# A change to a kernel

A Trainium2 kernel in Tile. Each change is traced through the code before it is run; then its result is given, and at the end why.

## The inputs

From the reference program:

~~~python
D_MODEL = 1024
BATCH = 1
SEQ = 512
DEPTH = 2
HEAD_DIM = 64
A_HEADS = 4
A_CONFIGS = ((128, 1), (512, 4), (2048, 16))
A_ROPE_DIMS = HEAD_DIM // 4
ROPE_THETA = 500000.0
B_Q_HEADS = 8
B_KV_HEADS = 2
B_AXIAL_THETA = 10000.0
C_HEADS = 4
C_ROWS_MAX = 8
C_COLS = 16
GRID_W = 64
Q_BLOCK = 128
D_FF = 4 * D_MODEL
A_WIDTH = A_HEADS * HEAD_DIM
B_Q_WIDTH = B_Q_HEADS * HEAD_DIM
B_KV_WIDTH = B_KV_HEADS * HEAD_DIM
C_WIDTH = C_HEADS * HEAD_DIM
N_BRANCHES = 3
QKV_COLS = 3 * A_WIDTH + B_Q_WIDTH + 2 * B_KV_WIDTH + 3 * C_WIDTH
IN_COLS = QKV_COLS + N_BRANCHES * D_MODEL
DEEPNORM_ALPHA = (2 * DEPTH) ** 0.25
DEEPNORM_BETA = (8 * DEPTH) ** -0.25
LN_EPS = 1e-5
RMS_EPS = 1e-6
NEG_INF = -1e30
kernel_name = "hybrid_dilated_axial_neighbourhood_encoder"
_drawn_inputs = setup_inputs
def setup_inputs(seed: int = 0) -> dict:
    key = jax.random.key(seed)
    ks = jax.random.split(key, 16)
    f32 = jnp.float32
    def normal(k, shape, scale):
        return jax.random.normal(k, shape, f32) * scale
    x = normal(ks[0], (BATCH, SEQ, D_MODEL), 1.0)
    w_in = normal(ks[1], (DEPTH, D_MODEL, IN_COLS), D_MODEL ** -0.5)
    b_gate = normal(ks[2], (DEPTH, N_BRANCHES * D_MODEL), 0.02)
    q_norm_b = 1.0 + normal(ks[3], (DEPTH, HEAD_DIM), 0.02)
    k_norm_b = 1.0 + normal(ks[4], (DEPTH, HEAD_DIM), 0.02)
    rpb_c = normal(ks[5], (DEPTH, C_HEADS, 2 * C_ROWS_MAX - 1, 2 * C_COLS - 1), 0.1)
    w_branch_a = normal(ks[6], (DEPTH, A_WIDTH, D_MODEL), A_WIDTH ** -0.5 * DEEPNORM_BETA)
    w_branch_b = normal(ks[7], (DEPTH, B_Q_WIDTH, D_MODEL), B_Q_WIDTH ** -0.5 * DEEPNORM_BETA)
    w_branch_c = normal(ks[8], (DEPTH, C_WIDTH, D_MODEL), C_WIDTH ** -0.5 * DEEPNORM_BETA)
    w_out = normal(ks[9], (DEPTH, D_MODEL, D_MODEL), D_MODEL ** -0.5 * DEEPNORM_BETA)
    ln1_g = 1.0 + normal(ks[10], (DEPTH, D_MODEL), 0.02)
    ln1_b = normal(ks[11], (DEPTH, D_MODEL), 0.02)
    w_up = normal(ks[12], (DEPTH, D_MODEL, D_FF), D_MODEL ** -0.5)
    w_down = normal(ks[13], (DEPTH, D_FF, D_MODEL), D_FF ** -0.5 * DEEPNORM_BETA)
    ln2_g = 1.0 + normal(ks[14], (DEPTH, D_MODEL), 0.02)
    ln2_b = normal(ks[15], (DEPTH, D_MODEL), 0.02)
    return {"x": x, "w_in": w_in, "b_gate": b_gate, "q_norm_b": q_norm_b,
            "k_norm_b": k_norm_b, "rpb_c": rpb_c, "w_branch_a": w_branch_a,
            "w_branch_b": w_branch_b, "w_branch_c": w_branch_c, "w_out": w_out,
            "ln1_g": ln1_g, "ln1_b": ln1_b, "w_up": w_up, "w_down": w_down,
            "ln2_g": ln2_g, "ln2_b": ln2_b}
def setup_inputs(seed=0):
    import zlib
    import numpy as np
    out = dict(_drawn_inputs(seed))
    spreads = {}
    factors = {'b_gate': 8.0, 'q_norm_b': 8.0, 'k_norm_b': 8.0, 'rpb_c': 8.0, 'w_branch_b': 2.82}
    for name, (base, spread) in spreads.items():
        noise = np.random.default_rng([zlib.crc32(name.encode()), seed]).standard_normal(out[name].shape)
        drawn = base * np.exp(spread * noise) if base else spread * noise
        out[name] = __import__('jax').numpy.asarray(drawn.astype(out[name].dtype))
    for name, factor in factors.items():
        out[name] = (out[name] * factor).astype(out[name].dtype)
    return out
~~~

## The kernel

This version passes the check below.

~~~python
from collections import deque
from contextlib import ExitStack, nullcontext
import numpy as np
import concourse.bass as bass
import concourse.tile as tile
from concourse import mybir
from concourse._compat import with_exitstack
from concourse.masks import make_identity
F32 = mybir.dt.float32
F32R = mybir.dt.float32r
AF = mybir.ActivationFunctionType
ALU = mybir.AluOpType
AX = mybir.AxisListType
P = 128
L = 2
S = 512
D = 1024
FF = 4096
KB = D // P
TB = S // P
HD = 64
GRID_W = 64
ROWS = S // GRID_W
CC = 16
RAWS = 2
AHEAD = 4
FIRST = [1, 1, 0, 0, 0, 0]
SQ = 32
NEG = -1e30
ALPHA = (2 * L) ** 0.25
LN_EPS = 1e-5
RMS_EPS = 1e-6
SCALE = HD ** -0.5
A_CONFIGS = ((128, 1), (512, 4), (2048, 16))
C_KEYS = {0: (0, 2), 1: (0, 3), 2: (1, 4), 3: (2, 4)}
C_OFF = {0: 0, 1: 256, 2: 640, 3: 1024}
C_WID = 1280
LINE = 16
class Split:
    def __init__(self, hi, lo):
        self.hi, self.lo = hi, lo
    def __getitem__(self, i):
        return Split(self.hi[i], self.lo[i])
    def map(self, f):
        return Split(f(self.hi), f(self.lo))
class Work:
    def __init__(self):
        self.queue = deque()
        self.owed = 0.0
    def add(self, *generators):
        self.queue.extend(generators)
    def step(self):
        try:
            return next(self.queue[0])
        except StopIteration:
            self.queue.popleft()
            return 0
    def pump(self, cost):
        self.owed += cost
        while self.queue and self.owed > 0:
            c = self.step()
            if c is None:
                break
            self.owed -= c
        self.owed = min(self.owed, 0.0)
    def finish(self, generator):
        while generator in self.queue:
            if self.step() is None:
                raise RuntimeError("blocked")
    def flush(self):
        while self.queue:
            if self.step() is None:
                raise RuntimeError("blocked")
class Chores:
    def __init__(self):
        self.queue = []
        self.turn = 0
    def add(self, generator):
        self.queue.append([generator, 0])
    def step(self, waits):
        for c in self.queue:
            if waits and c[1] > self.turn:
                continue
            try:
                n = next(c[0])
            except StopIteration:
                self.queue.remove(c)
                return True
            if n is not None:
                c[1] = self.turn + n
                return True
        return False
    def pump(self):
        self.turn += 1
        self.step(True)
        if len(self.queue) > 2:
            self.step(True)
    def flush(self):
        while self.queue:
            if not self.step(False):
                raise RuntimeError("blocked")
@with_exitstack
def encoder(ctx: ExitStack, tc: tile.TileContext, x, x_t, w_qkv, w_c, w_gate, b_gate, qn, kn, rpb,
            w_ba, w_bb, w_bc, w_out, ln1_g, ln1_b, w_up, w_down, ln2_g, ln2_b,
            mask_a, rope_a, rope_b, out):
    nc = tc.nc
    const = ctx.enter_context(tc.tile_pool(name="const", bufs=1))
    wts = ctx.enter_context(tc.tile_pool(name="wts", bufs=1))
    glob = ctx.enter_context(tc.tile_pool(name="glob", bufs=1))
    dram = ctx.enter_context(tc.tile_pool(name="dram", bufs=1, space=bass.MemoryType.DRAM))
    edge = ctx.enter_context(tc.tile_pool(name="edge", bufs=1, side="right"))
    edge.tile([P, LINE // 2], F32, name="edge")
    psum = ctx.enter_context(tc.tile_pool(name="psum", bufs=8, space=bass.MemoryType.PSUM))
    def bank(name):
        return psum.tile([P, 512], F32, tag="ps", name=name)
    def f32(ap):
        return ap.bitcast(F32)
    ident = const.tile([P, P], F32, name="ident")
    make_identity(nc, ident)
    nhalf = const.tile([P, 16], F32, name="nhalf")
    nc.vector.memset(nhalf, -0.5)
    def mm3(ps, lhs, rhs, start, stop):
        nc.tensor.matmul(ps, lhs.hi, rhs.hi, start=start, stop=False)
        nc.tensor.matmul(ps, lhs.hi, rhs.lo, start=False, stop=False)
        nc.tensor.matmul(ps, lhs.lo, rhs.hi, start=False, stop=stop)
    extra = [None]
    def cuts(i):
        return [slice(0, 512), slice(512, 1024)] if i < 2 else [slice(None)]
    class Stream:
        def __init__(self):
            self.todo, self.issued, self.ready = deque(), deque(), deque()
            self.used = [0, 0]
            self.turn, self.burst = 0, 1
            self.split_count = self.issue_count = 0
        def plan(self, srcs, more=None):
            more = more or [0] * len(srcs)
            self.todo.extend(zip(srcs, more))
        def split(self):
            raw, more, _ = self.issued.popleft()
            pool = extra[0] if more else wts
            self.used[more] += 1
            hi = pool.tile([P, 1024], F32R, tag="whi", name="whi", bufs=AHEAD)
            lo = pool.tile([P, 1024], F32R, tag="wlo", name="wlo", bufs=AHEAD)
            for s in cuts(self.split_count):
                nc.scalar.activation(hi[:, s], raw[:, s], AF.Copy)
                nc.vector.tensor_tensor(lo[:, s], raw[:, s], f32(hi[:, s]), op=ALU.subtract)
            self.split_count += 1
            w = Split(hi, lo)
            w.more = more
            self.ready.append(w)
        def issue(self):
            while self.todo and len(self.issued) < RAWS:
                src, more = self.todo.popleft()
                raw = wts.tile([P, 1024], F32, tag="raw", name="raw", bufs=RAWS)
                for s in cuts(self.issue_count):
                    nc.sync.dma_start(raw[:, s], src[:, s])
                self.issue_count += 1
                self.issued.append((raw, more, self.turn))
        def advance(self):
            self.turn += 1
            n = self.burst
            while n and self.issued and self.issued[0][2] < self.turn:
                more = self.issued[0][1]
                if self.used[more] == AHEAD:
                    break
                self.split()
                n -= 1
            self.issue()
        def take(self, k):
            if not self.ready:
                self.issue()
                self.split()
            w = self.ready.popleft()
            self.advance()
            v = w.map(lambda t: t.rearrange("p (k n) -> p k n", k=k))
            v.more = w.more
            return v
        def free(self, w):
            self.used[w.more] -= 1
    stream = Stream()
    def split_psum(dst, ps, scale=None):
        if scale is None:
            nc.scalar.activation(dst.hi, ps, AF.Copy)
            nc.vector.tensor_tensor(dst.lo, ps, f32(dst.hi), op=ALU.subtract)
        else:
            nc.scalar.activation(dst.hi, ps, AF.Copy, scale=scale)
            nc.vector.scalar_tensor_tensor(dst.lo, ps, scale, f32(dst.hi), op0=ALU.mult, op1=ALU.subtract)
    xT = Split(glob.tile([P, TB, KB, P], F32R, name="xTh"), glob.tile([P, TB, KB, P], F32R, name="xTl"))
    def transpose_in(tb, row):
        for g in range(2):
            ps = bank("pst")
            for j in range(4):
                k = 4 * g + j
                nc.tensor.transpose(ps[:, j * P:(j + 1) * P], row[:, k * P:(k + 1) * P], ident)
            split_psum(xT[:, tb, 4 * g:4 * g + 4], ps.rearrange("p (a b) -> p a b", a=4))
    def load_x(pool, src):
        xs = []
        for tb in range(TB):
            t = pool.tile([P, D], F32, tag=f"x{tb}", name="x")
            nc.sync.dma_start(t, src[tb * P:(tb + 1) * P, :])
            xs.append(t)
        return xs
    def add_stats(pool, z, ps, n, scale, st):
        s = slice(n * 512, (n + 1) * 512)
        nc.vector.scalar_tensor_tensor(z[:, s], z[:, s], scale, ps, op0=ALU.mult, op1=ALU.add)
        if st is not None:
            nc.vector.bn_stats(st[:, n], z[:, s])
    def layer_norm(pool, z, st, gb, after=None):
        mv = pool.tile([P, LINE], F32, tag="mv", name="mv", bufs=4)[:, :2]
        nc.vector.bn_aggr(mv, st.rearrange("p a b -> p (a b)"))
        ve = pool.tile([P, LINE], F32, tag="ve", name="ve", bufs=4)[:, :2]
        nc.vector.tensor_scalar(ve[:, :1], mv[:, 1:2], LN_EPS, None, op0=ALU.add)
        nc.gpsimd.tensor_tensor(ve[:, 1:], ve[:, :1], nhalf[:, :1], op=ALU.pow)
        nc.vector.scalar_tensor_tensor(z, z, mv[:, 0:1], gb[:, 0], op0=ALU.subtract, op1=ALU.mult)
        for s in (slice(0, 512), slice(512, 1024)):
            nc.vector.scalar_tensor_tensor(z[:, s], z[:, s], ve[:, 1:], gb[:, 1, s], op0=ALU.mult, op1=ALU.add)
            if after:
                after(s)
    def stats_tile(pool):
        return pool.tile([P, LINE], F32, tag="st", name="st", bufs=4)[:, :12].rearrange("p (a b) -> p a b", a=2)
    def load_gb(pool, g, b):
        t = pool.tile([P, 2, D], F32, tag="gb", name="gb", bufs=1)
        for i, v in enumerate((g, b)):
            nc.sync.dma_start(t[:, i], bass.AP(tensor=v.tensor, offset=v.offset, ap=[[0, P], [1, D]]))
        return t
    ropea = const.tile([P, 2, TB, 16], F32, name="ropea")
    ropeb = const.tile([P, 2, TB, HD], F32, name="ropeb")
    def by_columns(t):
        return t.rearrange("p (r q c) -> p q r c", r=ROWS, q=TB, c=CC)
    def blocks(t):
        return t.rearrange("p (q r c) -> p q r c", r=ROWS, q=TB, c=CC)
    def as_is(t):
        return t
    def attention(l, keep, qk, open_heads):
        work = Work()
        V, raws = {}, {}
        flags = set()
        chores = Chores()
        def value_tile():
            return pool.tile([P, TB, 2, 2 * HD], F32R, tag="v", name="v", bufs=3)
        def put_value(v, ps):
            split_psum(Split(v[..., :HD], v[..., HD:]), ps)
        def raw_tile(name, n):
            raws[name] = qk.tile([P, TB, n], F32, tag="rw", name="rw", bufs=1)
        def project(n, evac, cost, before=None, order=None):
            per = 1024 // n
            nw = KB // per
            w, ps = [], {}
            order = order or [(tb, i) for tb in range(TB) for i in range(nw)]
            for tb, i in order:
                if before:
                    before(tb, i)
                while len(w) <= i:
                    w.append(stream.take(per))
                if i == 0:
                    ps[tb] = bank("psq")[:, :n]
                for j in range(per):
                    k = i * per + j
                    mm3(ps[tb], xT[:, tb, k], w[i][:, j], k == 0, k == KB - 1)
                    yield cost
                if tb == TB - 1:
                    stream.free(w[i])
                if i == nw - 1:
                    evac(tb, ps[tb])
        def a_qk(tb, ps):
            if tb == 0:
                raw_tile("a", 512)
            nc.scalar.activation(raws["a"][:, tb], ps, AF.Copy)
            v = raws["a"][:, tb].rearrange("p (h d) -> p h d", d=HD)
            x1 = v[:, :, 0:16]
            t1 = qk.tile([P, 8, 16], F32, tag="ra1", name="ra1", bufs=1)
            t2 = qk.tile([P, 8, 16], F32, tag="ra2", name="ra2", bufs=1)
            cos = ropea[:, 0, tb][:, None, :].to_broadcast([P, 8, 16])
            s0 = ropea[:, 1, tb, 0:8][:, None, :].to_broadcast([P, 8, 8])
            s1 = ropea[:, 1, tb, 8:16][:, None, :].to_broadcast([P, 8, 8])
            nc.vector.tensor_tensor(t1, x1, cos, op=ALU.mult)
            nc.vector.tensor_tensor(t2[:, :, 0:8], v[:, :, 8:16], s0, op=ALU.mult)
            nc.vector.tensor_tensor(t2[:, :, 8:16], v[:, :, 0:8], s1, op=ALU.mult)
            nc.vector.tensor_tensor(x1, t1, t2, op=ALU.add)
        def a_v(tb, ps):
            if tb == 0:
                V["a"] = [value_tile(), value_tile()]
            for i in range(2):
                put_value(V["a"][i][:, tb], ps[:, i * P:(i + 1) * P].rearrange("p (h d) -> p h d", d=HD))
        def b_kv(tb, ps):
            if tb == 0:
                assert "a1" in flags
                raw_tile("b", 640)
                V["b"] = value_tile()
            nc.scalar.activation(raws["b"][:, tb, 512:], ps[:, :P], AF.Copy)
            put_value(V["b"][:, tb], ps[:, P:].rearrange("p (h d) -> p h d", d=HD))
        def b_q(tb, ps):
            nc.scalar.activation(raws["b"][:, tb, :512], ps, AF.Copy)
            chores.add(norm_rotate(tb))
        def norm_rotate(tb):
            raw = raws["b"][:, tb]
            r = raw.rearrange("p (h d) -> p h d", d=HD)
            sq = pool.tile([P, 10, HD], F32, tag="sq", name="sq", bufs=2)
            nc.scalar.activation(sq, r, AF.Square)
            cs = pool.tile([P, 2, 2, HD], F32, tag="cs", name="cs", bufs=1)
            nc.vector.tensor_tensor(cs, gqk, ropeb[:, :, tb][:, None].to_broadcast([P, 2, 2, HD]), op=ALU.mult)
            yield 1
            ss = pool.tile([P, 2, LINE], F32, tag="ss", name="ss", bufs=2)[:, :, :10]
            nc.vector.tensor_reduce(ss[:, 0], sq, axis=AX.X, op=ALU.add)
            nc.vector.tensor_scalar(ss[:, 0], ss[:, 0], 1.0 / HD, RMS_EPS, op0=ALU.mult, op1=ALU.add)
            nc.gpsimd.tensor_tensor(ss[:, 1], ss[:, 0], nhalf[:, :10], op=ALU.pow)
            yield 2
            nc.vector.tensor_tensor(r, r, ss[:, 1][:, :, None].to_broadcast([P, 10, HD]), op=ALU.mult)
            t2 = pool.tile([P, 10, HD], F32, tag="sq", name="t2", bufs=2)
            spans = ((0, 8), (8, 10))
            for i, (h0, h1) in enumerate(spans):
                r4, t4 = (t[:, h0:h1].rearrange("p h (a b d) -> p h a b d", a=2, b=2) for t in (r, t2))
                sin = cs[:, i, 1].rearrange("p (a b d) -> p a b d", a=2, b=2)
                for b in range(2):
                    nc.gpsimd.tensor_tensor(t4[:, :, :, b], r4[:, :, :, 1 - b],
                                            sin[:, None, :, b].to_broadcast([P, h1 - h0, 2, 16]), op=ALU.mult)
            yield 2
            for i, (h0, h1) in enumerate(spans):
                nc.vector.tensor_tensor(r[:, h0:h1], r[:, h0:h1],
                                        cs[:, i, 0][:, None, :].to_broadcast([P, h1 - h0, HD]), op=ALU.mult)
            nc.vector.tensor_tensor(r, r, t2, op=ALU.add)
            if tb == TB - 1:
                flags.add("b")
        def wide(out, name):
            w = stream.take(KB)
            ps = bank(name)
            out.append(ps)
            for k in range(KB):
                mm3(ps, w[:, k], xT[:, :, k], k == 0, k == KB - 1)
                yield 1
            stream.free(w)
        c_rows = {}
        def c_project(m):
            got = []
            yield from wide(got, "psc")
            c_rows[m] = keep.tile([P, S], F32, tag="t", name="ct", bufs=2)
            nc.scalar.activation(blocks(c_rows[m]), by_columns(got[0]), AF.Copy)
        def c_values(m):
            while m == 0 and "a" not in flags or m == 1 and ("a", 1) not in oT:
                yield None
            V["c", m] = value_tile()
            ps = bank("psv")
            for tb in range(TB):
                nc.tensor.transpose(ps[:, tb * P:(tb + 1) * P], c_rows[m][:, tb * P:(tb + 1) * P], ident)
            put_value(V["c", m], ps.rearrange("p (t h d) -> p t h d", t=TB, d=HD))
            yield 0.5
        pairs = {}
        def transposed(raw, col):
            ps = bank("psk")
            for tb in range(TB):
                nc.tensor.transpose(ps[:, tb * P:(tb + 1) * P], raw[:, tb, col:col + P], ident)
            return ps
        def head_k(ps, h, src=as_is, dst=as_is):
            k = Split(pool.tile([P, S], F32R, tag="kh", name="kh", bufs=3),
                      pool.tile([P, S], F32R, tag="kl", name="kl", bufs=3))
            own = slice(h * HD, (h + 1) * HD)
            for i in (h, 1 - h):
                to = slice(i * HD, (i + 1) * HD)
                nc.scalar.activation(dst(k.hi[to]), src(ps[own]), AF.Copy)
                nc.vector.tensor_tensor(dst(k.lo[to]), src(ps[own]), dst(f32(k.hi[own])), op=ALU.subtract)
            return k
        def head_q(ps, h, src=as_is, dst=as_is):
            q = pool.tile([P, S], F32R, tag="qs", name="qs", bufs=3)
            own, other = (slice(i * HD, (i + 1) * HD) for i in (h, 1 - h))
            nc.scalar.activation(dst(q[own]), src(ps[own]), AF.Copy, scale=SCALE)
            cut = [slice(None)] if src is as_is else [(slice(None), i) for i in range(TB)]
            for i in cut:
                nc.vector.scalar_tensor_tensor(dst(q[other])[i], src(ps[own])[i], SCALE, dst(f32(q[own]))[i],
                                               op0=ALU.mult, op1=ALU.subtract)
            return q
        def c_pair(m):
            got = []
            yield from wide(got, "psc")
            yield from wide(got, "psc")
            chores.add(prepare("c", m, *got, (by_columns, blocks)))
            yield 1
        def prepare(name, m, qt, kt, how=()):
            while name == "c" and ("ac", "ca")[m] not in flags:
                yield None
            ks, qs = [], []
            for i in range(2):
                if kt is not None:
                    ks.append(head_k(kt, i, *how))
                    yield 1
            for i in range(2):
                qs.append(head_q(qt, i, *how))
            if name == "b":
                if kt is not None:
                    pairs["kb"] = ks
                ks = [pairs["kb"][m // 2]] * 2
            pairs[name, m] = ks, qs
            yield 1
        def make_pair(name, m):
            kt = None
            if name == "a":
                qt, kt = transposed(raws["a"], m * P), transposed(raws["a"], 256 + m * P)
            else:
                if m == 0:
                    kt = transposed(raws["b"], 512)
                qt = transposed(raws["b"], m * P)
            flags.add(f"{name}{m}")
            return prepare(name, m, qt, kt)
        bias = {}
        def load_bias(h):
            bias[h] = pool.tile([P, C_WID], F32, tag="bias", name="bias", bufs=2)
            nc.sync.dma_start(bias[h], rpb[l, h])
        def keys_of(name, qb):
            return C_KEYS[qb] if name == "c" else (0, TB)
        def scores(name, h, qb):
            ks, qs = pairs[name, h // 2]
            q, k = qs[h % 2], ks[h % 2]
            k0, k1 = keys_of(name, qb)
            n = (k1 - k0) * P
            ps = bank("pss")[:, :n]
            nc.tensor.matmul(ps, q[:, qb * P:(qb + 1) * P], k.hi[:, k0 * P:k1 * P], start=True, stop=False)
            nc.tensor.matmul(ps, q[:, qb * P:(qb + 1) * P], k.lo[:, k0 * P:k1 * P], start=False, stop=True)
            p = pool.tile([P, S], F32, tag="p", name="p", bufs=3)[:, :n]
            st = pool.tile([P, LINE], F32, tag="stat", name="stat", bufs=4)
            if name == "b":
                s = ps
                nc.vector.tensor_reduce(st[:, 1:2], ps, axis=AX.X, op=ALU.max, negate=True)
                sign = 1.0
            else:
                s = p
                add = maska[:, (3 - qb) * P:(3 - qb) * P + S] if name == "a" else bias[h][:, C_OFF[qb]:C_OFF[qb] + n]
                nc.vector.tensor_tensor_reduce(s, ps, add, -1.0, 3e38, ALU.add, ALU.min, st[:, 1:2])
                sign = -1.0
            nc.scalar.activation(p, s, AF.Exp, bias=st[:, 1:2], scale=sign, accum_out=st[:, 2:3])
            def normalize():
                nc.vector.reciprocal(st[:, 3:4], st[:, 2:3])
                nc.gpsimd.tensor_scalar(p, p, st[:, 3:4], 1.0, op0=ALU.mult, op1=ALU.mult)
            return p, normalize
        squares, parts = {}, {}
        def turn(name, h, qb, p):
            if qb == 0:
                n = len(squares)
                sq = pool.tile([P, 4, TB, TB, SQ], F32, tag=f"tx{n % 3}", name="tx", bufs=1)
                squares[name, h] = n, sq
                for kb in range(TB):
                    q0, q1 = keys_of(name, kb)
                    for a, b in ((0, q0), (q1, TB)):
                        if a < b:
                            nc.gpsimd.memset(sq[:, :, kb, a:b], 0.0)
            k0, k1 = keys_of(name, qb)
            nc.vector.transpose(squares[name, h][1][:, :, k0:k1, qb].rearrange("p j k b -> p k j b"),
                                p.rearrange("p (k j a) -> p k j a", j=4, a=SQ))
        def gather(name, h, queues):
            n, sq = squares[name, h]
            lo = pool.tile([P, 4, TB, P], F32R, tag=f"ptl{n % 2}", name="ptl", bufs=1)
            parts[name, h] = Split(None, lo)
            for m in range(16):
                i, j = m % 4, m // 4
                queues[m % len(queues)].dma_start(f32(lo)[j * SQ:(j + 1) * SQ, i],
                                                  sq[i * SQ:(i + 1) * SQ, j].rearrange("a k q b -> a k (q b)"))
        def chosen(t, q0, q1):
            return t.rearrange("p i (q b) -> p i q b", q=TB)[:, :, q0:q1]
        def settle(name, h, kbs, engines=(nc.gpsimd, nc.gpsimd)):
            pt = parts[name, h]
            if pt.hi is None:
                pt.hi = pool.tile([P, 4, TB, P], F32R, tag=f"tx{squares[name, h][0] % 3}", name="pth", bufs=1)
            for kb in kbs:
                q = keys_of(name, kb)
                hi, lo = chosen(pt.hi[:, :, kb], *q), chosen(pt.lo[:, :, kb], *q)
                nc.scalar.activation(hi, f32(lo), AF.Copy)
                engines[kb % 2].tensor_tensor(lo, f32(lo), f32(hi), op=ALU.subtract)
        oT = {}
        def values(name, h):
            v = {"a": lambda: V["a"][h // 2][:, :, h % 2], "b": lambda: V["b"][:, :, h // 4],
                 "c": lambda: V["c", h // 2][:, :, h % 2]}[name]()
            pt = parts.pop((name, h))
            po = bank("pso")
            order = (1, 2, 0, 3) if name == "c" else range(TB)
            for i, kb in enumerate(order):
                q0, q1 = keys_of(name, kb)
                to = chosen(po.rearrange("p (i r) -> p i r", i=4), q0, q1)
                for n, part in enumerate((pt.hi, pt.lo)):
                    nc.tensor.matmul(to, v[:, kb], chosen(part[:, :, kb], q0, q1), start=(i, n) == (0, 0),
                                     stop=(i, n) == (TB - 1, 1), skip_group_check=True)
            half = (h % 2) * HD
            if half == 0:
                oT["part"] = pool.tile([P, S], F32, tag="of", name="of", bufs=1)
            of = oT["part"]
            dst, a, b = of[half:half + HD], po[:HD], po[HD:]
            if name == "c":
                to = dst.rearrange("p (i r q c) -> p i r q c", i=4, r=2, q=TB)
                cut = [(lambda t, r=r: t.rearrange("p (i q r c) -> p i r q c", i=4, q=TB, r=2)[:, :, r], to[:, :, r])
                       for r in range(2)]
            else:
                cut = [(lambda t: t.rearrange("p (i q b) -> p i q b", i=4, q=TB), dst.rearrange("p (q i b) -> p i q b", q=TB, i=4))]
            for f, to in cut:
                nc.scalar.activation(to, f(a), AF.Copy)
                nc.vector.tensor_tensor(to, to, f(b), op=ALU.add)
            if half:
                m = h // 2
                slot = {"a": (0, 1), "c": (2, 3), "b": (4, 0, 1, 2)}[name][m]
                o = Split(keep.tile([P, S], F32R, tag=f"oh{slot}", name="oh", bufs=1),
                          keep.tile([P, S], F32R, tag=f"ol{slot}", name="ol", bufs=1))
                split_psum(o, of)
                oT[name, m] = o
        merged = [None] * KB
        def gate(br, m, out):
            got = []
            yield from wide(got, "psg")
            j = br * KB + m
            nc.scalar.activation(out, got[0], AF.Tanh, bias=hb[:, j:j + 1], scale=0.5)
        def gates_a(ms):
            for m in ms:
                merged[m] = keep.tile([P, S], F32, tag=f"mg{m}", name="mg", bufs=1)
                yield from gate(0, m, merged[m])
        wbr = {}
        def branch(name, m, t):
            nk = 4 if name == "b" else 2
            per = 8 // nk
            if m % per == 0:
                wbr[name] = stream.take(8)
            w = wbr[name]
            ps = bank("psb")
            for k in range(nk):
                mm3(ps, w[:, (m % per) * nk + k], oT[name, k], k == 0, k == nk - 1)
                yield 1
            if m % per == per - 1:
                stream.free(w)
            nc.vector.scalar_tensor_tensor(t, t, 1.0, ps, op0=ALU.add, op1=ALU.mult)
        def branch_a():
            for m in range(KB):
                yield from branch("a", m, merged[m])
        def half_gate(name, m):
            t = keep.tile([P, S], F32, tag="t", name="t", bufs=2)
            yield from gate({"b": 1, "c": 2}[name], m, t)
            return t
        def gated(name, m, t=None):
            if t is None:
                t = yield from half_gate(name, m)
            yield from branch(name, m, t)
            nc.gpsimd.tensor_tensor(merged[m], merged[m], t, op=ALU.add)
        def branch_c():
            ts = []
            for m in range(KB + 1):
                if m < KB:
                    ts.append((yield from half_gate("c", m)))
                if m:
                    while ("c", 1) not in oT:
                        yield None
                    yield from gated("c", m - 1, ts[m - 1])
        g = lambda br, ms: [w_gate[l, br * KB + m] for m in ms]
        stream.plan(g(0, (0, 1)) + [w_qkv[l, i] for i in (10, 11)])
        stream.plan([w_c[l, i] for i in (0, 2, 4, 1, 3)])
        stream.plan([w_qkv[l, i] for i in (6, 7, 8, 9)] + [w_c[l, 5]])
        stream.plan(g(0, range(2, 8)) + [w_ba[l, 0], w_ba[l, 1]])
        for m in range(KB):
            stream.plan(g(2, [m]) + ([w_bc[l, m // 4]] if m in (1, 5) else []))
        cp = [c_pair(0), c_pair(1)]
        bq = project(512, b_q, 1)
        def before(tb, i):
            if l == 0:
                if i == 0 and tb < 2:
                    late.popleft()()
                if (tb, i) in ((0, 3), (1, 3)):
                    late.popleft()()
            elif i == 0 and tb in (1, 2):
                late.popleft()()
        order = None
        if l == 0:
            order = [(tb, i) for i in range(4) for tb in range(2)] + [(tb, i) for tb in (2, 3) for i in range(4)]
        work.add(project(512, a_qk, 1, before, order))
        with tc.manual_schedule() if l == 0 else nullcontext():
            work.flush()
        pool = open_heads()
        hb = keep.tile([P, 4 * KB], F32, tag="hb", name="hb")[:, :3 * KB]
        nc.sync.dma_start(hb, b_gate[l])
        nc.vector.tensor_scalar(hb, hb, 0.5, None, op0=ALU.mult)
        gqk = pool.tile([P, 2, 2, HD], F32, tag="gqk", name="gqk", bufs=1)
        for i, w in enumerate((qn, kn)):
            nc.sync.dma_start(gqk[:, i], bass.AP(tensor=w.tensor, offset=w[l].offset, ap=[[0, P], [HD, 2], [1, HD]]))
        if l == 0:
            nc.sync.dma_start(ropeb, rope_b)
        maska = pool.tile([P, 3 * P + S], F32, tag="bias", name="maska", bufs=2)
        nc.sync.dma_start(maska, mask_a)
        work.add(project(256, a_v, 0.5))
        work.pump(4)
        chores.add(make_pair("a", 0))
        while chores.queue:
            chores.pump()
            work.pump(2)
        work.flush()
        load_bias(0)
        work.add(gates_a((0, 1)), project(256, b_kv, 0.5), cp[0], c_project(0), cp[1], c_values(0), bq,
                 c_project(1), gates_a((2,)), c_values(1), gates_a(range(3, 8)), branch_a(), branch_c())
        slots = [(name, h, qb) for name, n in (("a", 4), ("c", 4), ("b", 8)) for h in range(n) for qb in range(TB)]
        rate = {"a": 2.1, "c": 2.75, "b": 1.5}
        def need(key):
            if key[:2] == ("c", 0) or key[:2] == ("c", 2):
                work.finish(cp[key[1] // 2])
            if key == ("b", 0):
                work.finish(bq)
            if key[1] % 2 == 0 and (key[0], key[1] // 2) not in pairs:
                if key == ("b", 0) and "b0" not in flags:
                    chores.flush()
                    chores.add(make_pair("b", 0))
                chores.flush()
        probs = deque()
        def ahead(i):
            if i < len(slots):
                nxt = slots[i]
                if nxt[2] == 0:
                    need(nxt[:2])
                p, normalize = scores(*nxt)
                probs.append(p)
                if nxt[2] == TB - 1:
                    flags.add(nxt[0] + "abcdefgh"[nxt[1]])
                return normalize
            return lambda: None
        ahead(0)()
        ahead(1)()
        for i, (name, h, qb) in enumerate(slots):
            normalize = ahead(i + 2)
            chores.pump()
            work.pump(rate[name])
            normalize()
            turn(name, h, qb, probs.popleft())
            if qb == TB - 1:
                gather(name, h, (nc.sync,) if i < len(slots) - 1 else (nc.sync, nc.scalar))
                if i > TB:
                    settle(*slots[i - TB][:2], (0, 1))
            if qb in (0, 1) and i >= 2 * TB:
                at = slots[i - 2 * TB][:2]
                if qb == 0:
                    settle(*at, (2, 3))
                else:
                    values(*at)
                    if at == ("a", 1):
                        flags.add("a")
            if name == "a" and h == 1 and qb == 0:
                chores.add(make_pair("a", 1))
            if qb == 2 and (name, h) in (("a", 3), ("c", 0), ("c", 1)):
                load_bias(1 if name == "a" else h + 2)
            if "b" in flags and "cc" in flags and "b0" not in flags:
                chores.add(make_pair("b", 0))
            if name == "b" and h % 2 == 1 and h < 7 and qb == 0:
                chores.add(make_pair("b", h // 2 + 1))
            chores.pump()
            work.pump(rate[name])
        work.flush()
        stream.plan(g(1, (0, 1)) + [w_bb[l, 0]])
        stream.plan([a for m in range(2, KB) for a in g(1, [m]) + ([w_bb[l, m // 2]] if m % 2 else [])])
        def drain(gen):
            while True:
                try:
                    next(gen)
                except StopIteration as e:
                    return e.value
        def tail():
            a, b = slots[-1 - TB][:2], slots[-1][:2]
            settle(*a, (2, 3))
            ts = [drain(half_gate("b", 0))]
            values(*a)
            settle(*b, range(TB), (nc.vector, nc.gpsimd))
            ts.append(drain(half_gate("b", 1)))
            values(*b)
            for m in range(KB):
                drain(gated("b", m, ts[m]))
                if m + 2 < KB:
                    ts.append(drain(half_gate("b", m + 2)))
                yield merged[m]
        return tail
    def token_major(lhs, n_k, half_done, done, between=None):
        ps = [[bank("psd") for _ in range(2)] for _ in range(TB)]
        held = []
        def step(k, w, tb, n):
            mm3(ps[tb][n], lhs[k][:, tb * P:(tb + 1) * P], w[:, n], k == 0, k == n_k - 1)
        for k in range(n_k):
            w = stream.take(2)
            if k < n_k - 4:
                for tb in range(TB):
                    for n in range(2):
                        step(k, w, tb, n)
                stream.free(w)
            else:
                held.append((k, w))
        for tb in range(TB):
            for n in range(2):
                for k, w in held:
                    step(k, w, tb, n)
                half_done(tb, n, ps[tb][n])
                if n == 0 and between:
                    between(tb)
            done(tb)
        for k, w in held:
            stream.free(w)
    late = deque()
    x_dram = x
    right = ExitStack()
    xp = right.enter_context(tc.tile_pool(name="x", bufs=1, side="right", reuse_waits="tile"))
    extra[0] = right.enter_context(tc.tile_pool(name="early", bufs=1, side="right", reuse_waits="tile"))
    stream.plan([w_qkv[0, i] for i in range(6)], FIRST)
    def split_x(tb, t, cut):
        for s in cut:
            nc.scalar.activation(xT.hi[:, tb, s], t[:, s], AF.Copy)
            nc.vector.tensor_tensor(xT.lo[:, tb, s], t[:, s], f32(xT.hi[:, tb, s]), op=ALU.subtract)
    for tb in range(TB):
        t = xp.tile([P, KB, P], F32, tag=f"x{tb}", name="xt")
        cut = [slice(0, 4), slice(4, 8)] if tb == 0 else [slice(0, 8)]
        for s in cut:
            nc.sync.dma_start(t[:, s], x_t[tb, :, s])
        late.append(lambda tb=tb, t=t, cut=cut: split_x(tb, t, cut))
        if tb == 0:
            stream.issue()
    nc.sync.dma_start(ropea, rope_a)
    for l in range(L):
        with ExitStack() as left:
            def pool(stack, name, side="left"):
                return stack.enter_context(tc.tile_pool(name=f"{name}{l}", bufs=1, side=side, reuse_waits="tile"))
            keep = pool(left, "keep")
            with ExitStack() as inner:
                def open_heads():
                    right.close()
                    return pool(inner, "heads")
                tail = attention(l, keep, pool(inner, "qk"), open_heads)()
                sums = [next(tail)]
            xp = pool(right, "x", "right")
            extra[0] = pool(right, "wts", "right")
            stream.plan([w_out[l, k] for k in range(KB)], [0, 1] * 4)
            for half in range(2):
                stream.plan([w_up[l, half * 16 + m] for m in range(16)], [0, 1] * 8)
                stream.plan([w_down[l, half * 16 + m] for m in range(16)], [0, 1] * 8)
            if l < L - 1:
                stream.plan([w_qkv[l + 1, i] for i in range(6)], FIRST)
            with ExitStack() as inner:
                mix = pool(inner, "mix", "right")
                gb = load_gb(mix, ln1_g[l], ln1_b[l])
                xs = load_x(xp, x_dram)
                mg = []
                for m in range(KB):
                    if m:
                        sums.append(next(tail))
                    t = Split(mix.tile([P, S], F32R, tag=f"mh{m}", name="mh"),
                              mix.tile([P, S], F32R, tag=f"ml{m}", name="ml"))
                    split_psum(t, sums[m], scale=0.5)
                    mg.append(t)
                left.close()
                st = [stats_tile(mix) for _ in range(TB)]
                def half_done(tb, n, ps):
                    add_stats(mix, xs[tb], ps, n, ALPHA, st[tb])
                def done(tb):
                    layer_norm(mix, xs[tb], st[tb], gb)
                    late.append(lambda: transpose_in(tb, xs[tb]))
                def between(tb):
                    if tb > 1:
                        late.popleft()()
                stream.burst = 2
                token_major(mg, KB, half_done, done, between)
                stream.burst = 1
            mlp = pool(left, "mlp")
            gb = load_gb(mlp, ln2_g[l], ln2_b[l])
            if l < L - 1:
                x_dram = dram.tile([S, D], F32, name="x_dram")
            for half in range(2):
                hid = []
                def hidden(m, ps):
                    r = mlp.tile([P, S], F32, tag="r", name="r", bufs=2)
                    nc.scalar.activation(r, ps, AF.Relu)
                    nc.vector.tensor_tensor(r, r, r, op=ALU.mult)
                    t = Split(mlp.tile([P, S], F32R, tag=f"hh{m}", name="hh"),
                              mlp.tile([P, S], F32R, tag=f"hl{m}", name="hl"))
                    split_psum(t, r)
                    hid.append(t)
                for m0 in range(0, 16, 4):
                    cut = [(0, 2), (2, 4)] if half == 0 and m0 == 0 else [(0, 4)]
                    ws, ps = [], []
                    for a, b in cut:
                        for i in range(4):
                            if a == 0:
                                ws.append(stream.take(KB))
                                ps.append(bank("psu"))
                            for k in range(KB):
                                mm3(ps[i][:, a * P:b * P], ws[i][:, k], xT[:, a:b, k], k == 0, k == KB - 1)
                            if b == TB:
                                stream.free(ws[i])
                                hidden(m0 + i, ps[i])
                            elif i in (0, 2):
                                late.popleft()()
                st = [stats_tile(mlp) for _ in range(TB)]
                def half_done(tb, n, ps):
                    add_stats(mlp, xs[tb], ps, n, 1.0 if half else ALPHA, st[tb] if half else None)
                def done(tb):
                    if not half:
                        return
                    z = xs[tb]
                    dst = (out if l == L - 1 else x_dram)[tb * P:(tb + 1) * P, :]
                    layer_norm(mlp, z, st[tb], gb, lambda s: nc.sync.dma_start(dst[:, s], z[:, s]))
                    if l < L - 1:
                        late.append(lambda: transpose_in(tb, z))
                def between(tb):
                    if half and l < L - 1 and tb > 1:
                        late.popleft()()
                stream.burst = 1 + half
                token_major(hid, 16, half_done, done, between)
                stream.burst = 1
    right.close()
def _tables():
    pos = np.arange(S)
    d = np.arange(3 * P + S)[None, :] - 3 * P - np.arange(P)[:, None]
    count = np.zeros(d.shape)
    for window, dil in A_CONFIGS:
        radius = window // (2 * dil)
        count += (d % dil == 0) & (np.abs(d) <= radius * dil)
    mask_a = np.where(count > 0, np.log(np.maximum(count, 1)), NEG).astype(np.float32)
    def angles(p, half, theta):
        inv = np.float32(theta) ** (-np.arange(half, dtype=np.float32) / np.float32(half))
        return (p.astype(np.float32)[:, None] * inv.astype(np.float32)[None, :]).astype(np.float32)
    def table(*angs):
        cos = np.concatenate([np.concatenate([np.cos(a)] * 2, -1) for a in angs], -1)
        sin = np.concatenate([np.concatenate([-np.sin(a), np.sin(a)], -1) for a in angs], -1)
        t = np.stack([cos, sin]).astype(np.float32)
        return np.ascontiguousarray(t.reshape(2, TB, P, -1).transpose(2, 0, 1, 3))
    rope_a = table(angles(pos, 8, 500000.0))
    rope_b = table(angles(pos // GRID_W, 16, 10000.0), angles(pos % GRID_W, 16, 10000.0))
    q = np.arange(TB)[:, None, None]
    c = (q * CC + np.arange(CC)[None, None, :])
    r = np.arange(ROWS)[None, :, None]
    cq = np.broadcast_to(c, (TB, ROWS, CC)).reshape(TB, P)
    rq = np.broadcast_to(r, (TB, ROWS, CC)).reshape(TB, P)
    c0 = np.clip(cq - CC // 2, 0, GRID_W - CC)
    idx = []
    for qb in range(TB):
        k0, k1 = C_KEYS[qb]
        ck, rk = cq[k0:k1].reshape(-1), rq[k0:k1].reshape(-1)
        ok = (ck[None] >= c0[qb][:, None]) & (ck[None] < c0[qb][:, None] + CC)
        at = (rk[None] - rq[qb][:, None] + 7) * 31 + np.clip(ck[None] - cq[qb][:, None] + 15, 0, 30)
        idx.append(np.where(ok, at, 15 * 31))
    return mask_a, rope_a, rope_b, np.concatenate(idx, -1)
def _by_features(w, n):
    k, m = w.shape
    return w.reshape(k // P, P, m // n, n).transpose(2, 1, 0, 3).reshape(m // n, P, -1)
def _by_rows(w, n):
    k = w.shape[0]
    per = 1024 // n
    return w.reshape(k // P // per, per, P, n).transpose(0, 2, 1, 3).reshape(-1, P, 1024)
def _swap(g):
    return np.stack([g, g.reshape(-1, 2, 2, 16)[:, :, ::-1].reshape(g.shape)], 1)
def kernel(x, w_in, b_gate, q_norm_b, k_norm_b, rpb_c, w_branch_a, w_branch_b, w_branch_c, w_out,
           ln1_g, ln1_b, w_up, w_down, ln2_g, ln2_b):
    import concourse.bacc as bacc
    from concourse.bass_utils import run_bass_kernel_spmd
    given = {k: np.asarray(v) for k, v in locals().items() if k not in ("bacc", "run_bass_kernel_spmd")}
    w_in = given["w_in"]
    mask_a, rope_a, rope_b, idx = _tables()
    cuts = {"a_qk": (0, 512), "a_v": (512, 768), "b_q": (768, 1280), "b_kv": (1280, 1536)}
    flat = given["rpb_c"].reshape(L, 4, -1)
    flat = np.concatenate([flat, np.full((L, 4, 1), NEG, flat.dtype)], -1)
    def branch(w):
        k = w.shape[0]
        m = 8 // (k // P)
        return w.reshape(k // P, P, 8 // m, m, P).transpose(2, 1, 3, 0, 4).reshape(-1, P, 1024)
    arrays = {
        "x": given["x"].reshape(S, D),
        "x_t": given["x"].reshape(TB, P, KB, P).transpose(0, 3, 2, 1),
        "w_qkv": np.stack([np.concatenate([_by_rows(w[:, a:b], b - a) for a, b in cuts.values()]) for w in w_in]),
        "w_c": np.stack([_by_features(w[:, 1536:2304], P) for w in w_in]),
        "w_gate": np.stack([_by_features(w[:, 2304:], P) for w in w_in]),
        "b_gate": given["b_gate"].reshape(L, 24, P).transpose(0, 2, 1),
        "qn": _swap(given["q_norm_b"]),
        "kn": _swap(given["k_norm_b"]),
        "rpb": flat[:, :, idx],
        "w_ba": np.stack([branch(w) for w in given["w_branch_a"]]),
        "w_bb": np.stack([branch(w) for w in given["w_branch_b"]]),
        "w_bc": np.stack([branch(w) for w in given["w_branch_c"]]),
        "w_out": given["w_out"].reshape(L, KB, P, D),
        "ln1_g": given["ln1_g"], "ln1_b": given["ln1_b"],
        "w_up": np.stack([_by_features(w, P) for w in given["w_up"]]),
        "w_down": given["w_down"].reshape(L, FF // P, P, D),
        "ln2_g": given["ln2_g"], "ln2_b": given["ln2_b"],
        "mask_a": mask_a, "rope_a": rope_a, "rope_b": rope_b,
    }
    arrays = {f"in_{k}": np.ascontiguousarray(v) for k, v in arrays.items()}
    nc = bacc.Bacc("TRN2", target_bir_lowering=False, num_devices=1, dynamic_dma_scratch_size=1024)
    args = [nc.dram_tensor(k, v.shape, mybir.dt.from_np(v.dtype), kind="ExternalInput").ap() for k, v in arrays.items()]
    args.append(nc.dram_tensor("out", (S, D), F32, kind="ExternalOutput").ap())
    with tile.TileContext(nc) as tc:
        encoder(tc, *args)
    r = run_bass_kernel_spmd(nc, [arrays], core_ids=[0])
    return r.results[0]["out"].reshape(1, S, D)
~~~

## The check

Each version is built for the chip and then run in the instruction-level simulator with its race detector on. The run must end, and the outputs must be finite and agree with the reference within bounds. A version can fail by a data race, a semaphore race, a deadlock, NaN or inf, wrong values, a read of memory that it has not written, or a refusal by the build. The simulator fills memory that was never written with NaN and refuses most reads of bytes that still belong to an earlier tile. Tile gives a tile its slot at its first write; tiles of one tag take their slots in the order in which the code first writes them, while other ready work may be reordered; a deadlock over slots is found when the kernel is built.

## Change 1, to the kernel above

~~~diff
--- before.py
+++ after.py
@@ -131,6 +131,7 @@
             self.todo, self.issued, self.ready = deque(), deque(), deque()
             self.used = [0, 0]
             self.turn, self.burst = 0, 1
+            self.lead = False
             self.split_count = self.issue_count = 0
         def plan(self, srcs, more=None):
             more = more or [0] * len(srcs)
@@ -159,13 +160,16 @@
         def advance(self):
             self.turn += 1
             n = self.burst
+            if self.lead:
+                self.issue()
             while n and self.issued and self.issued[0][2] < self.turn:
                 more = self.issued[0][1]
                 if self.used[more] == AHEAD:
                     break
                 self.split()
                 n -= 1
-            self.issue()
+            if not self.lead:
+                self.issue()
         def take(self, k):
             if not self.ready:
                 self.issue()
@@ -610,37 +614,37 @@
                     flags.add(nxt[0] + "abcdefgh"[nxt[1]])
                 return normalize
             return lambda: None
-        ahead(0)()
-        ahead(1)()
-        for i, (name, h, qb) in enumerate(slots):
-            normalize = ahead(i + 2)
-            chores.pump()
-            work.pump(rate[name])
-            normalize()
-            turn(name, h, qb, probs.popleft())
-            if qb == TB - 1:
-                gather(name, h, (nc.sync,) if i < len(slots) - 1 else (nc.sync, nc.scalar))
-                if i > TB:
-                    settle(*slots[i - TB][:2], (0, 1))
-            if qb in (0, 1) and i >= 2 * TB:
-                at = slots[i - 2 * TB][:2]
-                if qb == 0:
-                    settle(*at, (2, 3))
-                else:
-                    values(*at)
-                    if at == ("a", 1):
-                        flags.add("a")
-            if name == "a" and h == 1 and qb == 0:
-                chores.add(make_pair("a", 1))
-            if qb == 2 and (name, h) in (("a", 3), ("c", 0), ("c", 1)):
-                load_bias(1 if name == "a" else h + 2)
-            if "b" in flags and "cc" in flags and "b0" not in flags:
-                chores.add(make_pair("b", 0))
-            if name == "b" and h % 2 == 1 and h < 7 and qb == 0:
-                chores.add(make_pair("b", h // 2 + 1))
-            chores.pump()
-            work.pump(rate[name])
-        work.flush()
+        stream.lead = True
+        with tc.manual_schedule():
+            ahead(0)()
+            ahead(1)()
+            for i, (name, h, qb) in enumerate(slots):
+                normalize = ahead(i + 2)
+                chores.pump()
+                work.pump(rate[name])
+                normalize()
+                turn(name, h, qb, probs.popleft())
+                if qb == TB - 1:
+                    gather(name, h, (nc.sync,) if i < len(slots) - 1 else (nc.sync, nc.scalar))
+                if qb < TB - 1 and i >= 2 * TB:
+                    at = slots[i - 2 * TB][:2]
+                    if qb < 2:
+                        settle(*at, ((0, 1), (2, 3))[qb])
+                    else:
+                        values(*at)
+                        if at == ("a", 1):
+                            flags.add("a")
+                if name == "a" and h == 1 and qb == 0:
+                    chores.add(make_pair("a", 1))
+                if qb == 2 and (name, h) in (("a", 3), ("c", 0), ("c", 1)):
+                    load_bias(1 if name == "a" else h + 2)
+                if "b" in flags and "cc" in flags and "b0" not in flags:
+                    chores.add(make_pair("b", 0))
+                if name == "b" and h % 2 == 1 and h < 7 and qb == 0:
+                    chores.add(make_pair("b", h // 2 + 1))
+                chores.pump()
+                work.pump(rate[name])
+            work.flush()
         stream.plan(g(1, (0, 1)) + [w_bb[l, 0]])
         stream.plan([a for m in range(2, KB) for a in g(1, [m]) + ([w_bb[l, m // 2]] if m % 2 else [])])
         def drain(gen):
@@ -651,17 +655,21 @@
                     return e.value
         def tail():
             a, b = slots[-1 - TB][:2], slots[-1][:2]
-            settle(*a, (2, 3))
-            ts = [drain(half_gate("b", 0))]
-            values(*a)
-            settle(*b, range(TB), (nc.vector, nc.gpsimd))
-            ts.append(drain(half_gate("b", 1)))
-            values(*b)
+            ts = []
+            with tc.manual_schedule():
+                settle(*a, range(TB))
+                ts.append(drain(half_gate("b", 0)))
+                values(*a)
+                settle(*b, range(TB), (nc.vector, nc.gpsimd))
+                ts.append(drain(half_gate("b", 1)))
+                values(*b)
             for m in range(KB):
-                drain(gated("b", m, ts[m]))
-                if m + 2 < KB:
-                    ts.append(drain(half_gate("b", m + 2)))
+                with tc.manual_schedule():
+                    drain(gated("b", m, ts[m]))
+                    if m + 2 < KB:
+                        ts.append(drain(half_gate("b", m + 2)))
                 yield merged[m]
+            stream.lead = False
         return tail
     def token_major(lhs, n_k, half_done, done, between=None):
         ps = [[bank("psd") for _ in range(2)] for _ in range(TB)]
~~~

### Trace

1. The diff in order.
 - `Stream.__init__`: new flag `lead`.
 - `advance`: with `lead`, `issue()` runs before the splits; tags `raw` (2), `whi`/`wlo` (4).
 - Main loop: `stream.lead = True`, then everything from `ahead(0)()` to `work.flush()` goes under `tc.manual_schedule()`, including what `chores` and `work` emit.
 - `settle` moves: parts (0, 1) from qb 3 of the next head to qb 0 two heads on, (2, 3) to qb 1, `values` to qb 2; tags `tx0..2`, `ptl0..1`, `of`, `oh*`, `ol*`, PSUM `ps`.
 - `tail`: `settle(*a, range(TB))`, manual blocks, and `stream.lead = False` after the last yield.

2. `lead`. In steady state one raw is issued: `issue()` makes two, the older is split, one remains. The third raw reuses the slot of one whose split was emitted an advance earlier. Can `issued[0]` be empty? The loop tests `self.issued`. Can `take` split with four weights held? `wide` frees its one, `project(512)` holds four and frees them before the next take, and a branch holds one beside a gate's one. No overcommit appears.

3. `stream.lead = False`. The caller does `sums = [next(tail)]` and then seven `next(tail)`: eight resumes for eight yields. The line after the loop is never reached, so `lead` stays True through the MLP and layer 1. Does that alter data? It only permutes issue and split; FIFO order of `todo`, `issued`, `ready` is unchanged. `token_major` holds four weights as 2+2 across the two pools. Harmless to values.

4. Moved settle. Head n is gathered at its qb 3 into `ptl{n%2}`; it is settled at qb 0 and 1 of head n+2 and used by `values` at qb 2. `gather` of n+2 writes the same `ptl` tag at qb 3, after that. `pth` of n takes `tx{n%3}` after gather n has read `sq`; `sq` of n+3 comes after `values(n)`. For n = 0: settle at slots 8 and 9, values at 10, gather of head 2 at 11. Last in the loop: head 13 gets values at slot 62. Head 14 is now wholly settled in `tail`, by `range(TB)`; head 15 too. All kbs are covered once.

5. Later `values` and their flags. "a" is set at slot 14; `V["c", 0]` reuses the slot of `V["a"][0]`, whose readers are then emitted. `("a", 1)` enters `oT` at slot 22; `c_values(1)` comes at work cost about 123, near slot 26, and is needed at slot 34. `oh0` is rewritten for b pair 1 at slot 54; `branch_a` ends at cost 179, near slot 40. These close.

6. What does the manual block require? Without it, other ready work may be reordered around a blocked first write. Under a manual schedule the emitted order on each engine is taken as the queue order; the Trainium skill's PSUM page says ScalarE, VectorE and GpSimdE queues are strict FIFO. So each slot's releasing reads must not sit behind its next first write on the same engine. Small tags: `p` (3 buffers): `scores(i+2)` follows `turn(i-1)`; fine. `stat` (4): one live; fine. `kh`, `qs` (3): for c pair 0 the "ac" flag means a heads 0 to 2 are scored, so the fifth and sixth tiles reuse released slots; fine. `bias` (2): each load follows the last scores of the tile it replaces.

7. `norm_rotate` tags. `sq`/`t2` share two slots, and `cs` has `bufs=1`. Phase 1 writes it: `nc.vector.tensor_tensor(cs, gqk, ...)`, then `yield 1`. Phase 3 reads its sin on GpSimd, then `yield 2`. Phase 4 reads its cos: `nc.vector.tensor_tensor(r[:, h0:h1], r[:, h0:h1], cs[:, i, 0]...)`. If phase 1 starts at chore turn t, the phases fall at t, t+1, t+3, t+5.
 Question: can the second chore's phase 1 be emitted before the first's phase 4?

8. Count it. Work before `bq`: 16 (two gates) + 16 (b_kv) + 17 + 8 + 17 + 0.5 = 74.5. Sixteen a slots at 2 × 2.1 give 67.2, then c pumps of 2.75. `bq` starts in the first pump of slot 17 (75.45). Each tb costs 8, about three pumps. tb 0 evacuates near 18b and adds chore 1; tb 1 near 20a; tb 2 near 21b; tb 3 near 23a. `prepare("c", 1)` is added in 17a and takes 17b, 18a, 18b and its stop in 19a.
 Chore 1: phase 1 at 19b, phase 2 at 20a, next allowed at 21a.
 Pump 20b: chore 1 is skipped by `c[1] > self.turn`, so chore 2 runs phase 1 and writes a new `cs`.
 Chore 1: phase 3 at 21a, phase 4 at 22a.
 So VectorE's emitted order is cs1 write, cs2 write, cos read of cs1.

9. Is this sensitive to the estimate? Chore 2 arrives three pumps after chore 1; chore 1 needs six pumps from arrival to its last phase, with idle turns at t+2 and t+4. By t+4 chore 2 is in the queue and takes that turn. `chores.flush()` would run them one after another, but `need` for slot 24 finds `("c", 1)` already in `pairs` and for slot 32 comes too late. A shift of one pump leaves the overlap.

10. Consequence. With one `cs` slot, cs2's first write must wait until cs1 is released, and that needs phase 4's Vector read, which stands behind cs2's write in the same queue. The old code emitted the same sequence, but there the scheduler could put chore 1's ready phases ahead of the blocked write. The manual block removes that freedom. `sq`/`t2` come out clean in the same trace: sq1, sq2, t2 of chore 1 in sq1's slot after its reduce at 20a.

11. Remaining places. In `tail`, half gates use tag `t` (2 buffers): `ts[m+2]` follows the gpsimd add of `gated(m)`; weights arrive in plan order g0, g1, bb0, g2, g3, bb1. PSUM held at once: two per waiting pair, one project or wide, one pss, one pso, at most six or so of eight. Nothing fails there.

12. Weighing. The stale `lead` is harmless and the moved settles close. The single `cs` slot, overlapped by interleaved chores inside a fixed order, makes a cycle on VectorE in layer 0. The forecast is that the build reports a deadlock over slots; the residual doubt is the exact ordering rule of `manual_schedule`, whose body is not printed.

Verdict before the run: it deadlocks (chance of passing: 17 in 100).

### Result

The version deadlocked.

~~~text
DeadlockException: Deadlock detected!
Tile cs_1386 (needed by I-1387, InstTensorTensor from kernel.py::305) is waiting for a slot of tag 'cs' (without tag= or offset=, a tile's tag is its name) of pool 'heads0' (bufs=1); all of that tag's slots are held by cs_1338.
Tile bias_1475 (needed by I-1476, InstDMACopy from kernel.py::410) is waiting for a slot of tag 'bias' (without tag= or offset=, a tile's tag is its name) of pool 'heads0' (bufs=2); all of that tag's slots are held by bias_1088, bias_1278.
If the tiles on a line above must be live at the same time, raise bufs= for their tag or give some of them another tag.
  line 887, in kernel: with tile.TileContext(nc) as tc:
~~~

## Trying a fix

Steps 7 to 10 found this: `cs_1386` is the second chore's table, `cs_1338` the first's, still owed its `cos` read in `heads0`. The `bias` line likely only follows VectorE's stall. Making each `norm_rotate` wait for the previous one restores order without another slot's memory.

~~~diff
--- before.py
+++ after.py
@@ -298,4 +298,6 @@
             chores.add(norm_rotate(tb))
         def norm_rotate(tb):
+            while tb and f"n{tb - 1}" not in flags:
+                yield None
             raw = raws["b"][:, tb]
             r = raw.rearrange("p (h d) -> p h d", d=HD)
@@ -326,4 +328,5 @@
             if tb == TB - 1:
                 flags.add("b")
+            flags.add(f"n{tb}")
         def wide(out, name):
             w = stream.take(KB)
~~~

Every read of one `cs` tile is now emitted before the next `cs` write, and `sq`/`t2` alternate over free slots. The four chores take longer: the last reaches about slot 31, past the need for `("b", 0)` at slot 30, where `chores.flush()` completes them in order and adds the pair; c head 3 is fully scored by then, so `kh` and `qs` have room. No memory is added. A later fault hidden by this one is the main risk. Chance of passing: 80 in 100.

The patched version passed the check.

The pass confirms that making each `norm_rotate` wait for its predecessor removes the cycle, and, with the `bias` lines untouched, that no separate cure was needed there. The patch cures the fault but gives up overlap between those chores; whether a second `cs` slot would fit was not run, nor was the patched version run on a chip. In the forecast, "adds the pair" belongs to `need`, through `chores.add`, not to `chores.flush()`. The unreached `stream.lead = False` remains to mend.

## Why change 1 failed

The deciding rule comes from the message and the code together: under a fixed engine order, a slot's last read must be emitted before the next tile's first write on that engine. Before change 1 the loop stood outside `tc.manual_schedule()`, and ready work could pass the blocked write. For the order in which change 1 emits the chores, the single slot sufficed only with that freedom.

On a chip. The build stops while the instructions are being ordered, so no program exists and nothing reaches a chip.

The trace in hindsight. Steps 7 to 10 decided it and hold. The result bears out the reading of `manual_schedule` that step 12 left in doubt, and the patched version passes with the manual blocks kept.

To carry over. When a region is put under a manual schedule, check each tag whose tiles outnumber its `bufs`: if, within the region and on an engine whose order it fixes, a tile's first write is emitted before the last use, on the same engine, of the tile whose slot it must take, the fixed order closes a cycle. A last use on another engine closes one as well where something ahead of it in that engine's fixed order waits for the write.
